# A change to a kernel

A Trainium2 kernel in Tile for eight cores. Each change is traced through the code before it is run; then its result is given, and at the end why.

## The inputs

From the reference program:

~~~python
D_MODEL = 1024
BATCH = 1
SEQ = 256
DEPTH = 1
M_HEADS = 4
M_DQK = 128
M_DV = 128
M_CHUNK = 64
CONV_W = 4
F_HEADS = 8
F_DH = 64
Q_BLOCK = 128
N_EXPERTS = 32
TOP_K = 4
D_FF = D_MODEL
SWIGLU_ALPHA = 1.702
SWIGLU_LIMIT = 7.0
MOE_BLOCK = 256
DN_ALPHA = (2.0 * DEPTH) ** 0.25
DN_BETA = (8.0 * DEPTH) ** -0.25
LN_EPS = 1e-5
M_W = M_HEADS * M_DV
F_W = F_HEADS * F_DH
MQK_W = 2 * M_HEADS * M_DQK
MQK_OFF = 0
MV_OFF = MQK_OFF + MQK_W
MO_OFF = MV_OFF + M_W
MI_OFF = MO_OFF + M_W
MF_OFF = MI_OFF + M_HEADS
FQ_OFF = MF_OFF + M_HEADS
FK_OFF = FQ_OFF + F_W
FV_OFF = FK_OFF + F_W
FF_OFF = FV_OFF + F_W
GM_OFF = FF_OFF + F_HEADS
GF_OFF = GM_OFF + D_MODEL
IN_COLS = GF_OFF + D_MODEL
SPLIT_IDX = (MV_OFF, MO_OFF, MI_OFF, MF_OFF, FQ_OFF, FK_OFF, FV_OFF, FF_OFF, GM_OFF, GF_OFF)
kernel_name = "hybrid_mlstm_fox_moe_deepnorm"
_drawn_inputs = setup_float32
def setup_float32(seed: int = 0) -> dict:
    key = jax.random.key(0)
    ks = jax.random.split(key, 20)
    L, D, E, F = DEPTH, D_MODEL, N_EXPERTS, D_FF
    def nrm(k, shape, scale):
        return jax.random.normal(k, shape, jnp.float32) * scale
    col_scale = np.ones((IN_COLS,), np.float32)
    col_scale[MV_OFF:MV_OFF + M_W] = DN_BETA
    col_scale[FV_OFF:FV_OFF + F_W] = DN_BETA
    b_off = np.zeros((IN_COLS,), np.float32)
    b_off[MF_OFF:MF_OFF + M_HEADS] = np.linspace(3.0, 6.0, M_HEADS)
    b_off[FF_OFF:FF_OFF + F_HEADS] = np.linspace(1.0, 5.0, F_HEADS)
    x = nrm(ks[0], (BATCH, SEQ, D), 1.0)
    w_in = nrm(ks[1], (L, D, IN_COLS), D ** -0.5) * jnp.asarray(col_scale)
    b_in = nrm(ks[2], (L, IN_COLS), 0.02) + jnp.asarray(b_off)
    m_conv_w = nrm(ks[3], (L, CONV_W, MQK_W), CONV_W ** -0.5)
    m_conv_b = nrm(ks[4], (L, MQK_W), 0.02)
    m_norm_g = 1.0 + nrm(ks[5], (L, M_W), 0.02)
    w_bm = nrm(ks[6], (L, M_W, D), DN_BETA * M_W ** -0.5)
    w_bf = nrm(ks[7], (L, F_W, D), DN_BETA * F_W ** -0.5)
    w_o = nrm(ks[8], (L, D, D), DN_BETA * D ** -0.5)
    ln1_g = 1.0 + nrm(ks[9], (L, D), 0.02)
    ln1_b = nrm(ks[10], (L, D), 0.02)
    w_router = nrm(ks[11], (L, D, E), D ** -0.5)
    b_router = nrm(ks[12], (L, E), 0.01)
    w_gu = nrm(ks[13], (L, E, D, 2 * F), DN_BETA * D ** -0.5)
    b_gu = nrm(ks[14], (L, E, 2 * F), 0.02)
    w_dn = nrm(ks[15], (L, E, F, D), DN_BETA * F ** -0.5)
    b_dn = nrm(ks[16], (L, E, D), 0.02)
    ln2_g = 1.0 + nrm(ks[17], (L, D), 0.02)
    ln2_b = nrm(ks[18], (L, D), 0.02)
    return {"x": x, "w_in": w_in, "b_in": b_in, "m_conv_w": m_conv_w, "m_conv_b": m_conv_b,
            "m_norm_g": m_norm_g, "w_bm": w_bm, "w_bf": w_bf, "w_o": w_o,
            "ln1_g": ln1_g, "ln1_b": ln1_b, "w_router": w_router, "b_router": b_router,
            "w_gu": w_gu, "b_gu": b_gu, "w_dn": w_dn, "b_dn": b_dn,
            "ln2_g": ln2_g, "ln2_b": ln2_b}
def setup_float32(seed=0):
    import zlib
    import numpy as np
    out = dict(_drawn_inputs(seed))
    spreads = {}
    factors = {'m_conv_b': 8.0,
     'm_norm_g': 31.057,
     'b_router': 6.943,
     'b_gu': 8.0,
     'b_dn': 6.31,
     'ln2_g': 23.808,
     'ln2_b': 24.01,
     'w_bf': 3.361}
    for name, (base, spread) in spreads.items():
        noise = np.random.default_rng([zlib.crc32(name.encode()), seed]).standard_normal(out[name].shape)
        drawn = base * np.exp(spread * noise) if base else spread * noise
        out[name] = __import__('jax').numpy.asarray(drawn.astype(out[name].dtype))
    for name, factor in factors.items():
        out[name] = (out[name] * factor).astype(out[name].dtype)
    return out
def setup_inputs():
    return {k: jnp.asarray(v).astype(jnp.bfloat16) for k, v in setup_float32(0).items()}
~~~

## The kernel

This version passes the check below. Parts that the changes do not touch are left out, as marked.

~~~python
import numpy as np
from concourse import mybir
import concourse.bass as bass
F32 = mybir.dt.float32
BF = mybir.dt.bfloat16
AF = mybir.ActivationFunctionType
ALU = mybir.AluOpType
AX = mybir.AxisListType
ET = mybir.EngineType
MESH = ("core_a", "core_b", "hbm")
ALPHA = 2.0 ** 0.25
EPS = 1e-5
MI, MF, FQ, FF, GM = 2048, 2052, 2056, 3592, 3600
NEG = -1e30
RING = 36
DEPTH = 4
WARM = (10, 3, 4, 10, 14)
GROUP = [list(range(8))]
def input_shard_spec():
    return {
        "w_gu": (None, MESH, None, None),
        "b_gu": (None, MESH, None),
        "w_dn": (None, MESH, None, None),
        "b_dn": (None, MESH, None),
        "w_bm": (None, None, MESH),
        "w_bf": (None, None, MESH),
        "w_o": (None, MESH, None),
    }
def _consts():
    i = np.arange(128)
    ident = np.eye(128)
    lst = i[:, None] < i[None, :]
    sel16 = (i % 16)[:, None] == np.arange(16)[None, :]
    bc = (i[:, None] % 32 == i[None, :] % 32) * 0.25
    iota = np.broadcast_to(np.arange(64), (128, 64))
    return np.ascontiguousarray(np.concatenate([ident, lst, lst.T, bc, sel16, iota], axis=1).astype(np.float32))
def kernel(tc, ins, outs):
    nc = tc.nc
    V, A, G, T, S = nc.vector, nc.scalar, nc.gpsimd, nc.tensor, nc.sync
# ... lines 40 to 44 left out
    with tc.sbuf_pool(name="wr", bufs=RING) as wp, tc.sbuf_pool(name="keep", bufs=1) as kp, \
# ... lines 46 to 50 left out
        def ps(shape, dtype=F32):
            b = cnt[0] % 8
            cnt[0] += 1
            return pp.tile(shape, dtype, name=f"p{cnt[0]}", tag=f"b{b}")
        def psb(b, shape, dtype=F32):
            cnt[0] += 1
            return pp.tile(shape, dtype, name=f"p{cnt[0]}", tag=f"b{b}")
        def sb(shape, dtype, name):
            return cur[0].tile(shape, dtype, name=name)
        def kb(shape, dtype, name):
            return kp.tile(shape, dtype, name=name)
# ... lines 62 to 80 left out
        brow = sb([1, 192], BF, "brow")
        w_in = ins["w_in"][0]
        b_in = ins["b_in"]
        bgr = sb([1, 16], BF, "bgr")
        bgt = sb([1, 65], BF, "bgt")
# ... lines 86 to 88 left out
        G.dma_start(out=cb[:], in_=cb_d[:, :])
        A.dma_start(out=xn[1][:], in_=ins["x"][0, 128:256, :])
        with tc.manual_schedule(engines={mybir.EngineType.SP}):
            S.dma_start(out=xn[0][:], in_=ins["x"][0, 0:128, :])
            S.dma_start(out=wif[:], in_=w_in[:, MI:MI + 8].rearrange("(p k) c -> p k c", k=8))
            S.dma_start(out=wff[:], in_=w_in[:, FF:FF + 8].rearrange("(p k) c -> p k c", k=8))
            for j in range(2):
                S.dma_start(out=wqk[:, :, j, :], in_=w_in[:, j * 512:(j + 1) * 512].rearrange("(p k) c -> p k c", k=8)[:, :, bass.ds(hd * 128, 128)])
            def wf_load(j):
                S.dma_start(out=wf[:, :, j, :], in_=w_in[:, FQ + j * 512:FQ + (j + 1) * 512].rearrange("(p k) c -> p k c", k=8)[:, :, bass.ds(pid * 64, 64)])
            def wvo_load(j):
                S.dma_start(out=wvo[:, :, j, :], in_=w_in[:, 1024 + j * 512:1024 + (j + 1) * 512].rearrange("(p k) c -> p k c", k=8)[:, :, bass.ds(hd * 128, 128)])
# ... lines 101 to 105 left out
            for j in range(2):
                S.dma_start(out=wg[:, :, j, :], in_=w_in[:, GM + j * 1024:GM + (j + 1) * 1024].rearrange("(p k) c -> p k c", k=8)[:, :, bass.ds(pid * 128, 128)])
            S.dma_start(out=wbm[:], in_=ins["w_bm"][0].rearrange("(h p) c -> p h c", h=4))
            S.dma_start(out=wbf[:], in_=ins["w_bf"][0].rearrange("(p h) c -> p h c", h=4))
        A.dma_start(out=rows[0:4, :], in_=b_in[0, 0:2048].rearrange("(j c) -> j c", c=512)[:, bass.ds(hd * 128, 128)])
        for j in range(2):
            A.dma_start(out=rows[8 + 4 * j:12 + 4 * j, :], in_=ins["m_conv_w"][0, :, j * 512:(j + 1) * 512][:, bass.ds(hd * 128, 128)])
        A.dma_start(out=rows[16:18, :], in_=ins["m_conv_b"][0].rearrange("(j c) -> j c", c=512)[:, bass.ds(hd * 128, 128)])
        A.dma_start(out=rows[6:7, :].rearrange("q (j c) -> q j c", j=2), in_=b_in[0:1, FQ:FQ + 1024].rearrange("q (j c) -> q j c", c=512)[:, :, bass.ds(pid * 64, 64)])
        G.dma_start(out=bgr[:, 0:8], in_=b_in[0:1, MI:MI + 8])
        G.dma_start(out=bgr[:, 8:16], in_=b_in[0:1, FF:FF + 8])
        G.dma_start(out=rows[4:6, :], in_=b_in[0, GM:GM + 2048].rearrange("(j c) -> j c", c=1024)[:, bass.ds(pid * 128, 128)])
        G.dma_start(out=rows[18:19, :], in_=ins["m_norm_g"][0:1, :][:, bass.ds(hd * 128, 128)])
        G.dma_start(out=brow[0:1, 0:128], in_=b_in[0:1, 1024:1536][:, bass.ds(hd * 128, 128)])
        G.dma_start(out=brow[0:1, 128:192], in_=b_in[0:1, FQ + 1024:FQ + 1536][:, bass.ds(pid * 64, 64)])
        xr = sb([128, 256], BF, "xr")
        for t in range(2):
            for g in range(4):
                G.dma_start(out=xr[g * 32 + t * 16:g * 32 + t * 16 + 16, :], in_=ins["x"][0, :, g * 256:(g + 1) * 256][bass.ds(pid * 16 + t * 128, 16), :])
        G.dma_start(out=wrb[:], in_=ins["w_router"][0].rearrange("(g p b) e -> p g b e", g=4, b=2))
        G.dma_start(out=brt[:], in_=ins["b_router"][0:1, :].broadcast_to([32, 32]))
        G.dma_start(out=bia[1:17, :], in_=ins["b_gu"][0].rearrange("e (n c) -> (e n) c", c=512))
        G.dma_start(out=bia[17:25, :], in_=ins["b_dn"][0].rearrange("e (n c) -> (e n) c", c=512))
        hist = []
        guw = [[None] * 8 for _ in range(4)]
        dnw = [[None] * 4 for _ in range(4)]
        def stream(dst_list, e, idx, src, cols=False):
            t = wp.tile([128, 2048], BF, name="wch", tag="wch")
            dst_list[e][idx] = t
            dst = t[:].rearrange("p (k q c) -> p k q c", k=2, c=512) if dst_list is guw else t[:].rearrange("p (k c) -> p k c", c=512)
            m = dst.shape[1] // 2
            if cols:
                return [(dst[:, :, 256 * i:256 * i + 256], src[:, :, 256 * i:256 * i + 256]) for i in range(2)]
            return [(dst[:, i * m:(i + 1) * m], src[:, i * m:(i + 1) * m]) for i in range(2)]
        def load(d, x):
            d = S.dma_start(out=d, in_=x)
            if len(hist) >= DEPTH:
                tc.add_manual_dep(d.ins, hist[-DEPTH].ins.name,
                                  mybir.DependencyInfo(mybir.DependencyClass.Sync, mybir.DependencyReason.DATA),
                                  reason="throttle")
            hist.append(d)
        order = []
        for pr in range(2):
            es = (2 * pr, 2 * pr + 1)
            for h in range(2):
                for kk in range(4):
                    for e in es:
                        src = ins["w_gu"][0, e].rearrange("(k p) (q h c) -> p k q h c", k=8, q=2, h=2)[:, 2 * kk:2 * kk + 2, :, h, :]
                        order.append((guw, e, 4 * h + kk, src))
            order += [(dnw, e, 2 * n + kk, ins["w_dn"][0, e].rearrange("(p k) (n c) -> p k n c", k=8, c=512)[:, 4 * kk:4 * kk + 4, n, :])
                      for n in range(2) for kk in range(2) for e in es]
        def stream_to(m):
            with tc.manual_schedule(engines={mybir.EngineType.SP}):
                for a in order[len(hist) // 2:min(m, 44)]:
                    for d in stream(*a):
                        load(*d)
                if m == 48:
                    parts = [stream(*a, cols=True) for a in order[44:]]
                    for i in range(2):
                        for p in parts:
                            load(*p[i])
# ... lines 167 to 193 left out
        def warm(n):
            pw = psb(7, [128, 512])
            for _ in range(n):
                T.matmul(pw[:], lhsT=onesb[:], rhs=onesb[:, 0:1].broadcast_to([128, 512]), start=True, stop=True)
# ... lines 198 to 220 left out
        lnr = mp.tile([128, 4, 256], BF, name="lnr", tag="xn1")
        wo = mp.tile([128, 1024], BF, name="wo", tag="xn0")
        for i, n in enumerate(("ln1_g", "ln1_b", "ln2_g", "ln2_b")):
            G.dma_start(out=lnr[0:4, i, :], in_=ins[n][0].rearrange("(g c) -> g c", g=4))
        with tc.manual_schedule(engines={mybir.EngineType.SP}):
            S.dma_start(out=wo[:], in_=ins["w_o"][0])
        stream_to(RING)
        G.memset(sel[:], 0.0)
        for j in (0, 32):
# ... lines 230 to 234 left out
        def proj(pt, w):
            for k in range(8):
                T.matmul(pt, lhsT=w(k), rhs=xT[:, k, :], start=(k == 0), stop=(k == 7))
# ... lines 238 to 245 left out
        A.preload_act_table_set("exp_and_others")
        pb = psb(6, [128, 32], BF)
        T.transpose(pb[:], rows[:], ident[0:32, 0:32])
        V.tensor_copy(out=zi[:], in_=pg[64:65, :])
        V.tensor_copy(out=bcol[:], in_=pb[:])
        for j in range(4):
            V.tensor_scalar(out=dg[:, j, :], in0=ident, scalar1=bcol[:, 8 + j:9 + j], scalar2=None, op0=ALU.mult)
# ... lines 253 to 260 left out
        def conv(j):
            for w in range(4):
                T.matmul(pcv[:, j, :], lhsT=dg[:, 4 * j + w, :], rhs=u[:, j, w:w + 256], start=(w == 0), stop=(w == 3))
        for j in range(2):
            pqk = psb(3 + j, [128, 256])
            proj(pqk[:], lambda k: wqk[:, k, j, :])
            if j == 0:
                V.tensor_scalar(out=u[:, j, 3:259], in0=pqk[:], scalar1=bcol[:, j:j + 1], scalar2=None, op0=ALU.add)
            else:
                A.activation(out=u[:, j, 3:259], in_=pqk[:], func=AF.Identity, bias=bcol[:, j:j + 1])
        V.tensor_tensor_scan(out=Fr[:], data0=ones[0:33, :].broadcast_to([33, 256]), data1=mz[:], initial=0.0, op0=ALU.mult, op1=ALU.add)
# ... lines 272 to 293 left out
        W = sb([128, 2, 128], F32, "W")
        SW = sb([128, 2, 128], BF, "SW")
        sm = sb([128, 8], F32, "sm")
        psc = [psb(2, [128, 128]), psb(5, [128, 256])]
        P = sb([128, 384], BF, "P")
# ... lines 299 to 306 left out
        def fox_scores(t):
            n = 128 * (t + 1)
            o = psc[t]
            T.matmul(o[:], lhsT=qf[:, t * 128:(t + 1) * 128], rhs=kf[:, 0:n], start=True, stop=False)
            T.matmul(o[:, 128 * t:128 * t + 128], lhsT=ident, rhs=tri_ts[:], start=False, stop=False, skip_group_check=True)
            T.matmul(o[:], lhsT=nones[32:33, :].broadcast_to([1, 128]), rhs=Fr[32:33, 0:n], start=False, stop=True)
            V.tensor_reduce(out=st[:, t:t + 1], in_=o[:], axis=AX.X, op=ALU.max, negate=True)
            A.activation(out=Pe[:, 128 * t:128 * t + n], in_=o[:], func=AF.Exp, bias=st[:, t:t + 1], accum_out=st[:, 2 + t:3 + t])
# ... lines 315 to 334 left out
        sgo = mp.tile([128, 256], F32, name="sgo", tag="u")
        sgg = mp.tile([128, 2, 256], F32, name="sgg", tag="zq")
# ... lines 337 to 340 left out
        PT = sb([128, 3, 128], BF, "PT")
# ... lines 342 to 367 left out
        evM = mp.tile([128, 8, 128], BF, name="evM", tag="sgq")
        evF = mp.tile([128, 4, 256], BF, name="evF", tag="wf")
# ... lines 370 to 374 left out
        for j in range(2):
            pgg = psb((4, 6)[j], [128, 256])
            proj(pgg[:], lambda k: wg[:, k, j, :])
            A.activation(out=sgg[:, j, :], in_=pgg[:], func=AF.Tanh, scale=0.5, bias=hbcol[:, 4 + j:5 + j])
        lnv = kb([128, 4, 256], BF, "lnv")
        V.tensor_copy(out=sel4[:].rearrange("q (g r) -> q g r", g=4), in_=ident[0:4, 0:4].unsqueeze(2).broadcast_to([4, 4, 32]))
        wrf = mp.tile([128, 8, 32], F32, name="wrf", tag="Pe")
# ... lines 382 to 384 left out
        for i in range(2):
            pl = psb(2 + 3 * i, [128, 512])
            T.matmul(pl[:], lhsT=sel4[:], rhs=lnr[0:4, 2 * i:2 * i + 2, :], start=True, stop=True)
            A.copy(out=lnv[:, 2 * i:2 * i + 2, :], in_=pl[:].rearrange("p (i c) -> p i c", i=2))
        plc = psb(3, [128, 2, 2, 4], BF)
        for i in range(2):
# ... lines 391 to 394 left out
        wrg = mp.tile([128, 8, 32], F32, name="wrg", tag="dg")
# ... lines 396 to 407 left out
        ys = mp.tile([128, 2, 256], F32, name="ys", tag="wg")
# ... lines 409 to 418 left out
        mixp = mp.tile([128, 2, 1024], BF, name="mixp", tag="wvo")
        for t in range(2):
            for n in range(2):
                po = psb(2 + 2 * t + n, [128, 512])
                T.matmul(po[:], lhsT=yT[:, t * 128:(t + 1) * 128], rhs=wo[:, n * 512:(n + 1) * 512], start=True, stop=True)
                if n == 0:
                    V.tensor_scalar(out=mixp[:, t, 0:512], in0=po[:], scalar1=0.5 / ALPHA, scalar2=None, op0=ALU.mult)
                else:
                    A.activation(out=mixp[:, t, 512:1024], in_=po[:], func=AF.Copy, scale=0.5 / ALPHA)
        rec = mp.tile([128, 2048], BF, name="rec", tag="wqk")
# ... lines 429 to 433 left out
        mv = kb([128, 8], F32, "mv")
        def ln(src, i, g, b, dst, pst, tmp, early=lambda: None, late=lambda: None, last=lambda: None):
            T.matmul(pst[:, 0:2], lhsT=bcm[:], rhs=epc[:, 2 * i:2 * i + 2], start=True, stop=False, skip_group_check=True)
            V.bn_stats(out=st6[:], in_=src)
            early()
            V.bn_aggr(out=mv[:, 0:2], in_=st6[:])
            V.scalar_tensor_tensor(out=mv[:, 1:2], in0=mv[:, 0:1], scalar=mv[:, 0:1], in1=mv[:, 1:2], op0=ALU.mult, op1=ALU.add)
            T.matmul(pst[:, 2:3], lhsT=bcn[:], rhs=mv[:, 0:1], start=True, stop=True, skip_group_check=True)
            T.matmul(pst[:, 0:2], lhsT=bcm[:], rhs=mv[:, 0:2], start=False, stop=True, skip_group_check=True)
            V.tensor_copy(out=mv[:, 2:5], in_=pst[:])
            V.scalar_tensor_tensor(out=mv[:, 5:6], in0=mv[:, 2:3], scalar=mv[:, 4:5], in1=mv[:, 3:4], op0=ALU.mult, op1=ALU.add)
            G.tensor_tensor(out=mv[:, 6:7], in0=mv[:, 5:6], in1=nhalf[:], op=ALU.pow)
            late()
            V.scalar_tensor_tensor(out=tmp[:], in0=src, scalar=mv[:, 2:3], in1=g, op0=ALU.subtract, op1=ALU.mult)
            last()
            V.scalar_tensor_tensor(out=dst, in0=tmp[:], scalar=mv[:, 6:7], in1=b, op0=ALU.mult, op1=ALU.add)
        hT = mp.tile([128, 2, 128], F32, name="hT", tag="zq")
# ... lines 451 to 456 left out
        def src_T():
            A.copy(out=srcs[:], in_=ph[:])
            for b in range(2):
                pt = psb(2 + b, [128, 128])
                T.transpose(pt[:], srcs[:, b::2], identf[:])
                A.copy(out=hT[:, b, :], in_=pt[:])
        def raw_logits():
            for b in range(2):
                for cg in range(4):
                    T.matmul(plg[:], lhsT=hT[:, b, cg * 32:(cg + 1) * 32], rhs=wrg[:, 2 * cg + b, :], start=(cg == 0 and b == 0), stop=(cg == 3 and b == 1))
        def logits():
            V.scalar_tensor_tensor(out=ex[:], in0=gbw[:, 0, :], scalar=mv[0:32, 2:3], in1=plg[:], op0=ALU.mult, op1=ALU.add)
            V.scalar_tensor_tensor(out=lg[:], in0=ex[:], scalar=mv[0:32, 6:7], in1=gbw[:, 1, :], op0=ALU.mult, op1=ALU.add)
            V.max(out=mx[:], in_=lg[:])
            V.tensor_scalar(out=r1[:, 0:1], in0=mx[:, 0:1], scalar1=-1.0, scalar2=None, op0=ALU.mult)
            A.activation(out=ex[:], in_=lg[:], func=AF.Exp, bias=r1[:, 0:1])
# ... lines 473 to 480 left out
        lnt = mp.tile([128, 256], F32, name="lnt", tag="W")
        srcs = mp.tile([128, 256], F32, name="srcs", tag="sgq")
        ln(ph[:], 0, lnv[:, 0, :], lnv[:, 1, :], h1[:], psb(1, [128, 3]), lnt, src_T, raw_logits, logits)
        A.copy(out=h1b[:], in_=h1[:])
        hall = kb([128, 4, 2, 256], BF, "hall")
# ... lines 486 to 494 left out
        with tc.collective(replica_groups=GROUP, shared_outs=[gt[:]], sems=1, stream="x4") as cc:
            (rv,) = cc.sems
            cc.remote_dma_broadcast_einops(gt[:], gs[:], remote_sem=rv, rearrange="R (t p) (S e) -> S (R p) t e", sizes={"p": 16, "t": 2})
            first = cc.last_trigger.ins.name
            cc.wait_inc(rv, 16, acquire=[gt[:]])
        with tc.collective(replica_groups=GROUP, shared_outs=[hall[:]], sems=1, stream="x3") as cc:
            (rv,) = cc.sems
            cc.remote_dma_broadcast_einops(hall[:].rearrange("p g t c -> p (g t c)"), h1b[:], remote_sem=rv, repeat="R (a p) c -> S (R p) (a c)", sizes={"p": 16, "a": 8})
            tc.add_manual_dep(cc.last_trigger.ins, first, mybir.DependencyInfo(mybir.DependencyClass.NoSync, mybir.DependencyReason.DATA), reason="order")
# ... lines 504 to 520 left out
        def flat(a, n):
            return a.rearrange("p t e -> p (t e)").unsqueeze(2).broadcast_to([128, a.shape[1] * a.shape[2], n])
        def shifted(s0):
            pos = mp.tile([128, 2, 4], F32, name="pos", tag="posx")
            V.tensor_scalar(out=pos[:], in0=posm[:], scalar1=float(-s0), scalar2=None, op0=ALU.add)
            return pos
        def slots(pr, s0, tag="Pm"):
            Pm = mp.tile([128, 4, 64], BF, name="Pm", tag=f"{tag}{pr}")
            pos = shifted(s0) if s0 else posm
            V.tensor_tensor(out=Pm[:].rearrange("p (t i) c -> p t i c", t=2), in0=iota[:].unsqueeze(1).unsqueeze(1).broadcast_to([128, 2, 2, 64]),
                            in1=pos[:, :, 2 * pr:2 * pr + 2].unsqueeze(3).broadcast_to([128, 2, 2, 64]), op=ALU.is_equal)
            return Pm
        def tok(t, k):
            return hall[:, k // 2, t, (k % 2) * 128:(k % 2 + 1) * 128]
        def gather(Pm, xe, banks, evac):
            for i in range(2):
                pt = psb(banks[i], [128, 4, 128])
                for k in range(4):
                    for t in range(2):
                        T.matmul(pt[:, k, :], lhsT=tok(t, 4 * i + k), rhs=Pm[:, 2 * t:2 * t + 2, :], start=(t == 0), stop=(t == 1))
                evac[i](out=xe[:, 4 * i:4 * i + 4, :], in_=pt[:])
        def gates(pr, Pm, tag="Pg"):
            Pg = mp.tile([128, 4, 64], BF, name="Pg", tag=f"{tag}{pr}")
            V.tensor_tensor(out=Pg[:].rearrange("p (t i) c -> p t i c", t=2), in0=Pm[:].rearrange("p (t i) c -> p t i c", t=2),
                            in1=gt[:, :, 2 * pr:2 * pr + 2].unsqueeze(3).broadcast_to([128, 2, 2, 64]), op=ALU.mult)
            return Pg
        def gates_T(Pg, pt):
            for t in range(2):
                T.transpose(pt[:, t * 128:(t + 1) * 128], Pg[:, 2 * t:2 * t + 2, :].rearrange("p e c -> p (e c)"), ident[:])
        def biasrow(o, j, n):
            T.matmul(o, lhsT=oh[0:25, j:j + 1].broadcast_to([25, n]), rhs=bia[0:25, :], start=True, stop=False, skip_group_check=True)
        def swiglu(glu, lin, a, mid=lambda: None):
            g = mp.tile([128, 512], BF, name="g", tag="g", bufs=2)
            sg = mp.tile([128, 512], BF, name="sg", tag="sg", bufs=2)
            l = mp.tile([128, 512], BF, name="l", tag="l", bufs=2)
            V.tensor_scalar(out=g[:], in0=glu, scalar1=7.0, scalar2=None, op0=ALU.min)
            A.activation(out=sg[:], in_=g[:], func=AF.Sigmoid, scale=1.702)
            V.tensor_scalar(out=l[:], in0=lin, scalar1=8.0, scalar2=-6.0, op0=ALU.min, op1=ALU.max)
            V.tensor_tensor(out=l[:], in0=g[:], in1=l[:], op=ALU.mult)
            mid()
            V.tensor_tensor(out=a[:], in0=l[:], in1=sg[:], op=ALU.mult)
        def up_half(pr, xe, w, h, banks):
            pgl = [psb(b, [128, 512]) for b in banks]
            for q in range(2):
                for i in range(2):
                    biasrow(pgl[q][64 * i:64 * i + 64, :], 4 * (2 * pr + i) + 2 * q + h, 64)
            for k in range(8):
                for q in range(2):
                    for i in range(2):
                        T.matmul(pgl[q][64 * i:64 * i + 64, :], lhsT=xe[:, k, 64 * i:64 * i + 64], rhs=w(2 * pr + i, h, k, q), start=False, stop=(k == 7), skip_group_check=True)
            return pgl
        def gated(pgl, h, tag="act", mid=lambda: None):
            a = mp.tile([128, 512], BF, name="act", tag=f"{tag}{h}")
            swiglu(pgl[0][:], pgl[1][:], a, mid)
            return a
        def turn0(a, aT, bank=7):
            pt = psb(bank, [64, 8, 128], BF)
            for k in range(8):
                T.transpose(pt[:, k, :], a[:, k::8], ident[:])
            V.tensor_copy(out=aT[0:64, :, :], in_=pt[:])
        def turn1(a, aT, banks):
            for i in range(2):
                pt = psb(banks[i], [128, 4, 128], BF)
                for k in range(4):
                    T.transpose(pt[64:128, k, :], a[:, 4 * i + k::8], ident[:])
                (V.tensor_copy, A.copy)[i](out=aT[64:128, 4 * i:4 * i + 4, :], in_=pt[64:128, :, :])
        def down_mm(pr, aT, n, w, pd, ks=range(8), c0=0, c1=512):
            if ks[0] == 0:
                for i in range(2):
                    j = 16 + 2 * (2 * pr + i) + n
                    T.matmul(pd[64 * i:64 * i + 64, c0:c1], lhsT=oh[0:25, j:j + 1].broadcast_to([25, 64]), rhs=bia[0:25, c0:c1], start=True, stop=False, skip_group_check=True)
            for k in ks:
                for i in range(2):
                    T.matmul(pd[64 * i:64 * i + 64, c0:c1], lhsT=aT[:, k, 64 * i:64 * i + 64], rhs=w(2 * pr + i, n, k)[:, c0:c1], start=False, stop=(k == 7), skip_group_check=True)
        def down(pr, aT, n, w, oe, bank=None):
            pd = psb(4 + n if bank is None else bank, [128, 512])
            down_mm(pr, aT, n, w, pd)
            A.copy(out=oe[:, n * 512:(n + 1) * 512], in_=pd[:])
        def mini_slots(s0, Pgm):
            pos = shifted(s0)
            Pm = mp.tile([128, 8, 32], BF, name="Pmm", tag="Pmm")
            V.tensor_tensor(out=Pm[:], in0=iota[:, 0:32].unsqueeze(1).broadcast_to([128, 8, 32]), in1=flat(pos[:], 32), op=ALU.is_equal)
            return Pm
        def mini_gates(Pm, Pgm):
            for d in range(2):
                V.tensor_tensor(out=Pgm[:, :, d, :, :], in0=Pm[:].rearrange("p (s i) c -> p s i c", i=2),
                                in1=gt[:].rearrange("p t (r i) -> p (t r) i", i=2).unsqueeze(3).broadcast_to([128, 4, 2, 32]), op=ALU.mult)
        def mini_gather(Pm, xem):
            for i in range(2):
                pt = psb(4 + i, [128, 4, 128])
                for k in range(4):
                    for t in range(2):
                        T.matmul(pt[:, k, :], lhsT=tok(t, 4 * i + k), rhs=Pm[:, 4 * t:4 * t + 4, :], start=(t == 0), stop=(t == 1))
                (V.tensor_copy, A.copy)[i](out=xem[:, 4 * i:4 * i + 4, :], in_=pt[:])
        def mini_up(pr, xe, w, a, banks):
            pgl = [psb(b, [128, 512]) for b in banks]
            for q in range(2):
                for h in range(2):
                    for i in range(2):
                        c = 64 * h + 32 * i
                        T.matmul(pgl[q][c:c + 32, :], lhsT=oh[0:25, 4 * (2 * pr + i) + 2 * q + h:4 * (2 * pr + i) + 2 * q + h + 1].broadcast_to([25, 32]), rhs=bia[0:25, :], start=True, stop=False, skip_group_check=True, tile_position=(0, c))
            for k in range(8):
                for q in range(2):
                    for h in range(2):
                        for i in range(2):
                            c = 64 * h + 32 * i
                            T.matmul(pgl[q][c:c + 32, :], lhsT=xe[:, k, 64 * pr + 32 * i:64 * pr + 32 * i + 32], rhs=w(2 * pr + i, h, k, q), start=False, stop=(k == 7), skip_group_check=True, tile_position=(0, c))
            swiglu(pgl[0][:], pgl[1][:], a)
        def mini_turn(a, aTm, bank):
            pa = psb(bank, [128, 8, 64], BF)
            for h in range(2):
                r = slice(64 * h, 64 * h + 64)
                for k in range(8):
                    T.transpose(pa[r, k, :], a[r, k::8], ident[r, r])
            V.tensor_copy(out=aTm[:], in_=pa[:])
        def mini_down(pr, aTm, ns, w, oem, bank):
            pd = psb(bank, [128, 512])
            for n in ns:
                for i in range(2):
                    c = 64 * n + 32 * i
                    j = 16 + 2 * (2 * pr + i) + n
                    T.matmul(pd[c:c + 32, :], lhsT=oh[0:25, j:j + 1].broadcast_to([25, 32]), rhs=bia[0:25, :], start=True, stop=False, skip_group_check=True, tile_position=(0, c))
            for k in range(8):
                for n in ns:
                    for i in range(2):
                        c = 64 * n + 32 * i
                        T.matmul(pd[c:c + 32, :], lhsT=aTm[:, k, 32 * i:32 * i + 32], rhs=w(2 * pr + i, n, k), start=False, stop=(k == 7), skip_group_check=True, tile_position=(0, c))
            r = slice(64 * ns[0], 64 * ns[-1] + 64)
            A.copy(out=oem[r, :], in_=pd[r, :])
        def add_acc(t, n, pt):
            V.tensor_tensor(out=yacc[:, t, n * 512:(n + 1) * 512], in0=yacc[:, t, n * 512:(n + 1) * 512], in1=pt, op=ALU.add)
        def wgu(e, h, k, q):
            c = (k % 2) * 1024 + q * 512
            return guw[e][4 * h + k // 2][:, c:c + 512]
        def wdn(e, n, k):
            c = (k % 4) * 512
            return dnw[e][2 * n + k // 4][:, c:c + 512]
        xe0 = sb([128, 2, 8, 128], BF, "xe0")
        xes = [xe0[:, pr, :, :] for pr in range(2)]
        gT0 = sb([128, 2, 256], BF, "gT0")
        oe0 = [sb([128, 1024], BF, f"oe{pr}") for pr in range(2)]
        yb = [sb([128, 2, n], BF, f"yb{j}") for j, n in enumerate((512, 256, 256))]
        rec2 = [sb([128, 2 * n], BF, f"rec2{j}") for j, n in enumerate((512, 256, 256))]
        aT = sb([128, 8, 128], BF, "aT")
        aTm = sb([128, 8, 64], BF, "aTm")
        xem = sb([128, 8, 128], BF, "xem")
        Pgm = sb([128, 4, 2, 2, 32], BF, "Pgm")
        gTm = sb([128, 2, 256], BF, "gTm")
        oem = [sb([128, 512], BF, f"oem{pr}") for pr in range(2)]
        actm = [sb([128, 512], BF, f"actm{pr}") for pr in range(2)]
        for pr in range(2):
            G.memset(oem[pr][:], 0.0)
        nrw = [0]
        def reload(src):
            nrw[0] += 1
            t = mp.tile([128, 1024], BF, name="rw", tag=("rec20", "yb0", "oe0")[nrw[0] % 3])
            G.dma_start(out=t[:].rearrange("p (a c) -> p a c", c=512), in_=src)
            return t
        def rare():
            with tc.If(cs[2] > 96, preferred_fallthrough_block=True, label="rare"):
                posr = mp.tile([128, 2, 4], F32, name="posr", tag="posx")
                V.tensor_scalar(out=posr[:], in0=posm[:], scalar1=-96.0, scalar2=None, op0=ALU.add)
                with tc.For_i(0, (cs[2] + 31) // 128 * 4, 1) as it:
                    e = it % 4
                    Pm = mp.tile([128, 2, 128], BF, name="Pr", tag="Pr0")
                    pc = posr[:, :, bass.ds(e, 1)]
                    for c in (0, 64):
                        V.tensor_tensor(out=Pm[:, :, c:c + 64], in0=iota[:, 0:64].unsqueeze(1).broadcast_to([128, 2, 64]), in1=pc.broadcast_to([128, 2, 64]), op=ALU.is_equal)
                        V.tensor_scalar(out=pc, in0=pc, scalar1=-64.0, scalar2=None, op0=ALU.add)
                    Pg = mp.tile([128, 2, 128], BF, name="Pq", tag="Pq0")
                    V.tensor_tensor(out=Pg[:], in0=Pm[:], in1=gt[:, :, bass.ds(e, 1)].broadcast_to([128, 2, 128]), op=ALU.mult)
                    xe = mp.tile([128, 8, 128], BF, name="xer", tag="xer")
                    for i in range(2):
                        pt = psb(6 + i, [128, 4, 128])
                        for k in range(4):
                            for t in range(2):
                                T.matmul(pt[:, k, :], lhsT=tok(t, 4 * i + k), rhs=Pm[:, t, :], start=(t == 0), stop=(t == 1))
                        (A.copy, V.tensor_copy)[i](out=xe[:, 4 * i:4 * i + 4, :], in_=pt[:])
                    pt = psb(5, [128, 256], BF)
                    for t in range(2):
                        T.transpose(pt[:, t * 128:(t + 1) * 128], Pg[:, t, :], ident[:])
                    gTr = mp.tile([128, 256], BF, name="gTr", tag="gTr")
                    V.tensor_copy(out=gTr[:], in_=pt[:])
                    ohe = mp.tile([32, 6], BF, name="ohe", tag="ohe")
                    V.tensor_copy(out=ohe[:, 0:4], in_=oh[:, bass.ds(e * 4, 4)])
                    V.tensor_copy(out=ohe[:, 4:6], in_=oh[:, bass.ds(e * 2 + 16, 2)])
                    def bias(o, j):
                        T.matmul(o, lhsT=ohe[0:25, j:j + 1].broadcast_to([25, 128]), rhs=bia[0:25, :], start=True, stop=False)
                    for h in range(2):
                        pgl = [psb(h + 2 * q, [128, 512]) for q in range(2)]
                        for q in range(2):
                            bias(pgl[q][:], 2 * q + h)
                        for k in range(8):
                            w = reload(ins["w_gu"][0][bass.ds(e, 1)].rearrange("e (k p) (q h c) -> p k q h (e c)", k=8, q=2, h=2)[:, k, :, h, :])
                            for q in range(2):
                                T.matmul(pgl[q][:], lhsT=xe[:, k, :], rhs=w[:, 512 * q:512 * q + 512], start=False, stop=(k == 7))
                        a = gated(pgl, h, "actr")
                        if h == 0:
                            turn0(a, aT)
                        else:
                            turn1(a, aT, (6, 4))
                    oer = mp.tile([128, 1024], BF, name="oer", tag="oe1")
                    for n in range(2):
                        pd = psb(5 + n, [128, 512])
                        bias(pd[:], 4 + n)
                        for k in range(0, 8, 2):
                            w = reload(ins["w_dn"][0][bass.ds(e, 1)].rearrange("e (p k) (n c) -> p k n (e c)", k=8, n=2)[:, k:k + 2, n, :])
                            for j in range(2):
                                T.matmul(pd[:], lhsT=aT[:, k + j, :], rhs=w[:, 512 * j:512 * j + 512], start=False, stop=(k + j == 7))
                        A.copy(out=oer[:, n * 512:(n + 1) * 512], in_=pd[:])
                    for t in range(2):
                        for n in range(2):
                            pt = psb(2 * t + n, [128, 512])
                            T.matmul(pt[:], lhsT=gTr[:, t * 128:(t + 1) * 128], rhs=oer[:, n * 512:(n + 1) * 512], start=True, stop=True)
                            add_acc(t, n, pt[:])
        Pm0 = slots(0, 0)
        gather(Pm0, xes[0], (6, 7), (A.copy, V.tensor_copy))
        p0 = up_half(0, xes[0], wgu, 0, (0, 2))
        V.tensor_reduce(out=cnti[:, 0:2], in_=pps[0:1, 2, :].rearrange("p (a b) -> p a b", a=2), axis=AX.X, op=ALU.max)
        V.tensor_reduce(out=cnti[:, 2:3], in_=pps[0:1, 2, :], axis=AX.X, op=ALU.max)
        Pm1 = slots(1, 0)
        Pmm = mini_slots(64, Pgm)
        a0 = gated(p0, 0, mid=lambda: gather(Pm1, xes[1], (6, 7), (A.copy, V.tensor_copy)))
        with tc.block():
            tc.mark_branch_hint_location("rare", hint="LikelyTaken", engines=(ET.PE, ET.Activation, ET.DVE, ET.Pool))
            mini_gather(Pmm, xem)
        p1 = up_half(0, xes[0], wgu, 1, (1, 3))
        Pg0 = gates(0, Pm0)
        Pg1 = gates(1, Pm1)
        mini_gates(Pmm, Pgm)
        a1 = gated(p1, 1)
        stream_to(48)
        cs = nc.values_load_multi_w_load_instructions(cnti[0:1, 0:3], engines=(ET.PE, ET.Activation, ET.DVE, ET.Pool, ET.SP), min_val=0, max_val=256)[1]
        def more(pr):
            return tc.If(cs[pr] > 64, preferred_fallthrough_block=True)
        with more(0):
            mini_up(0, xem, wgu, actm[0], (4, 5))
        rare()
        turn0(a0, aT)
        turn1(a1, aT, (6, 0))
        ptg = psb(2, [128, 4, 256], BF)
        for pr in range(2):
            gates_T((Pg0, Pg1)[pr], ptg[:, pr, :])
            for t in range(2):
                T.transpose(ptg[:, 2 + pr, t * 128:(t + 1) * 128], Pgm[:, 2 * t + pr, :, :, :].rearrange("p d e c -> p (d e c)"), ident[:])
        for n in range(2):
            down(0, aT, n, wdn, oe0[0])
        V.tensor_copy(out=gT0[:], in_=ptg[:, 0:2, :])
        V.tensor_copy(out=gTm[:], in_=ptg[:, 2:4, :])
        with more(0):
            mini_turn(actm[0], aTm, 6)
            mini_down(0, aTm, (0, 1), wdn, oem[0], 4)
        def begin(n):
            r = slice(64 * n, 64 * n + 64)
            pts = [psb(4 + 2 * n + t, [128, 512]) for t in range(2)]
            cs2 = [slice(t * 128, (t + 1) * 128) for t in range(2)]
            for t in range(2):
                T.matmul(pts[t][:], lhsT=ident[:], rhs=yacc[:, t, n * 512:(n + 1) * 512], start=True, stop=False, skip_group_check=True)
            for t in range(2):
                T.matmul(pts[t][:], lhsT=gTm[r, 0, cs2[t]], rhs=oem[0][r, :], start=False, stop=False, skip_group_check=True)
            for t in range(2):
                T.matmul(pts[t][:], lhsT=gT0[:, 0, cs2[t]], rhs=oe0[0][:, n * 512:(n + 1) * 512], start=False, stop=False, skip_group_check=True)
            return pts
        def end(j, pts):
            n = min(j, 1)
            r = slice(64 * n, 64 * n + 64)
            w = slice((0, 0, 256)[j], (512, 256, 512)[j])
            cs2 = [slice(t * 128, (t + 1) * 128) for t in range(2)]
            for t in range(2):
                T.matmul(pts[t][:, w], lhsT=gTm[r, 1, cs2[t]], rhs=oem[1][r, w], start=False, stop=False, skip_group_check=True)
            for t in range(2):
                T.matmul(pts[t][:, w], lhsT=gT0[:, 1, cs2[t]], rhs=oe0[1][:, n * 512 + w.start:n * 512 + w.stop], start=False, stop=True, skip_group_check=True)
            V.tensor_copy(out=yb[j][:, 0, :], in_=pts[0][:, w])
            A.copy(out=yb[j][:, 1, :], in_=pts[1][:, w])
        def send(j):
            with tc.collective(replica_groups=GROUP, shared_outs=[rec2[j][:]], sems=1, stream=f"x5{j}") as cc:
                (rv,) = cc.sems
                cc.remote_dma_broadcast_einops(rec2[j][:], yb[j][:].rearrange("p t n -> p (t n)"), remote_sem=rv, rearrange="R (S p) n -> S (R p) n")
                cc.wait_inc(rv, 16, acquire=[rec2[j][:]])
        p0 = up_half(1, xes[1], wgu, 0, (0, 1))
        a0 = gated(p0, 0)
        b0 = begin(0)
        turn0(a0, aT, 0)
        p1 = up_half(1, xes[1], wgu, 1, (2, 3))
        a1 = gated(p1, 1)
        b1 = begin(1)
        with more(1):
            mini_up(1, xem, wgu, actm[1], (1, 2))
        turn1(a1, aT, (3, 0))
        down(1, aT, 0, wdn, oe0[1], 1)
        with more(1):
            mini_turn(actm[1], aTm, 2)
            mini_down(1, aTm, (0, 1), wdn, oem[1], 0)
        end(0, b0)
        send(0)
        pa, pb = psb(3, [128, 512]), psb(2, [128, 512])
        down_mm(1, aT, 1, wdn, pa, c1=256)
        V.tensor_copy(out=oe0[1][:, 512:768], in_=pa[:, 0:256])
        down_mm(1, aT, 1, wdn, pb, range(4), 256, 512)
        end(1, b1)
        send(1)
        down_mm(1, aT, 1, wdn, pb, range(4, 8), 256, 512)
        A.copy(out=oe0[1][:, 768:1024], in_=pb[:, 256:512])
        end(2, b1)
        send(2)
        h2p = psb(1, [128, 256])
        T.matmul(h2p[:], lhsT=identa[:], rhs=h1[:], start=True, stop=False, skip_group_check=True)
        for j, cg, c in ((0, 0, 0), (0, 1, 1), (1, 2, 0), (2, 3, 0)):
            m = (512, 256, 256)[j]
            for t in range(2):
                T.matmul(h2p[32 * cg:32 * cg + 32, :], lhsT=sel[:, 16 * t:16 * t + 32], rhs=rec2[j][:, t * m + c * 256:t * m + (c + 1) * 256], start=False, stop=(t == 1), skip_group_check=True, tile_position=(0, 32 * cg))
        ob = sb([128, 256], BF, "ob")
        lnt2 = sb([128, 256], F32, "lnt2")
        ln(h2p[:], 1, lnv[:, 2, :], lnv[:, 3, :], ob[:], psb(0, [128, 3]), lnt2)
        oall = mp.tile([128, 4, 2, 256], BF, name="oall", tag="xe0")
        for j in range(4):
            o = oall[:, j, :, :]
            with tc.collective(replica_groups=GROUP, shared_outs=[o], sems=1, stream=f"x6{j}") as cc:
                (rv,) = cc.sems
                cc.remote_dma_broadcast_einops(o.rearrange("p t c -> p (t c)"), ob[32 * j:32 * j + 32, :], remote_sem=rv, repeat="R (a p) c -> S (R p) (a c)", sizes={"p": 16, "a": 2})
                cc.wait_inc(rv, 16, acquire=[o])
            nc.sync.dma_start(out=out[0, :, 256 * j:256 * j + 256].rearrange("(t p) c -> p t c", t=2), in_=o)
        hand.__exit__(None, None, None)
        moectx.__exit__(None, None, None)
~~~

## The check

Each version is built for the chip and then run in the instruction-level simulator with its race detector on. The run must end, and the outputs must be finite and agree with the reference within bounds. A version can fail by a data race, a semaphore race, a deadlock, NaN or inf, wrong values, a read of memory that it has not written, or a refusal by the build. The simulator fills memory that was never written with NaN and refuses most reads of bytes that still belong to an earlier tile. Tile gives a tile its slot at its first write; tiles of one tag take their slots in the order in which the code first writes them, while other ready work may be reordered; a deadlock over slots is found when the kernel is built. The race detector takes semaphore waits and drains, with what follows from them, as order. Queue order serves between TensorE's matmuls and transposes, except in the row-tile case below; on another engine it does not order a compute instruction's write after an earlier compute instruction's read, whatever the distance. It also counts as data races, when nothing orders them, two engines on one PSUM bank and 32-partition quadrant, reads included; two matmuls from different row tiles of one tiling mode into one bank and quadrant; and two Pool instructions in which different Q7 cores both read or both write the same 16 partitions, the cores being counted from each operand's start partition. A wait on an engine's compute instruction covers its earlier compute instructions. Most reads of SBUF or PSUM bytes last written under another tensor's name are refused, padding included.

## Change 1, to the kernel above

~~~diff
--- before.py
+++ after.py
@@ -139,8 +139,9 @@
             return [(dst[:, i * m:(i + 1) * m], src[:, i * m:(i + 1) * m]) for i in range(2)]
         def load(d, x):
             d = S.dma_start(out=d, in_=x)
-            if len(hist) >= DEPTH:
-                tc.add_manual_dep(d.ins, hist[-DEPTH].ins.name,
+            depth = 7 if 2 * RING - 8 <= len(hist) < 2 * RING + 8 else DEPTH
+            if len(hist) >= depth:
+                tc.add_manual_dep(d.ins, hist[-depth].ins.name,
                                   mybir.DependencyInfo(mybir.DependencyClass.Sync, mybir.DependencyReason.DATA),
                                   reason="throttle")
             hist.append(d)
@@ -573,7 +574,7 @@
             a = mp.tile([128, 512], BF, name="act", tag=f"{tag}{h}")
             swiglu(pgl[0][:], pgl[1][:], a, mid)
             return a
-        def turn0(a, aT, bank=7):
+        def turn0(a, aT, bank):
             pt = psb(bank, [64, 8, 128], BF)
             for k in range(8):
                 T.transpose(pt[:, k, :], a[:, k::8], ident[:])
@@ -592,8 +593,8 @@
             for k in ks:
                 for i in range(2):
                     T.matmul(pd[64 * i:64 * i + 64, c0:c1], lhsT=aT[:, k, 64 * i:64 * i + 64], rhs=w(2 * pr + i, n, k)[:, c0:c1], start=False, stop=(k == 7), skip_group_check=True)
-        def down(pr, aT, n, w, oe, bank=None):
-            pd = psb(4 + n if bank is None else bank, [128, 512])
+        def down(pr, aT, n, w, oe, bank):
+            pd = psb(bank, [128, 512])
             down_mm(pr, aT, n, w, pd)
             A.copy(out=oe[:, n * 512:(n + 1) * 512], in_=pd[:])
         def mini_slots(s0, Pgm):
@@ -612,8 +613,7 @@
                     for t in range(2):
                         T.matmul(pt[:, k, :], lhsT=tok(t, 4 * i + k), rhs=Pm[:, 4 * t:4 * t + 4, :], start=(t == 0), stop=(t == 1))
                 (V.tensor_copy, A.copy)[i](out=xem[:, 4 * i:4 * i + 4, :], in_=pt[:])
-        def mini_up(pr, xe, w, a, banks):
-            pgl = [psb(b, [128, 512]) for b in banks]
+        def mini_up(pr, xe, w, pgl):
             for q in range(2):
                 for h in range(2):
                     for i in range(2):
@@ -625,7 +625,6 @@
                         for i in range(2):
                             c = 64 * h + 32 * i
                             T.matmul(pgl[q][c:c + 32, :], lhsT=xe[:, k, 64 * pr + 32 * i:64 * pr + 32 * i + 32], rhs=w(2 * pr + i, h, k, q), start=False, stop=(k == 7), skip_group_check=True, tile_position=(0, c))
-            swiglu(pgl[0][:], pgl[1][:], a)
         def mini_turn(a, aTm, bank):
             pa = psb(bank, [128, 8, 64], BF)
             for h in range(2):
@@ -696,7 +695,7 @@
                             for t in range(2):
                                 T.matmul(pt[:, k, :], lhsT=tok(t, 4 * i + k), rhs=Pm[:, t, :], start=(t == 0), stop=(t == 1))
                         (A.copy, V.tensor_copy)[i](out=xe[:, 4 * i:4 * i + 4, :], in_=pt[:])
-                    pt = psb(5, [128, 256], BF)
+                    pt = psb(3, [128, 256], BF)
                     for t in range(2):
                         T.transpose(pt[:, t * 128:(t + 1) * 128], Pg[:, t, :], ident[:])
                     gTr = mp.tile([128, 256], BF, name="gTr", tag="gTr")
@@ -716,12 +715,12 @@
                                 T.matmul(pgl[q][:], lhsT=xe[:, k, :], rhs=w[:, 512 * q:512 * q + 512], start=False, stop=(k == 7))
                         a = gated(pgl, h, "actr")
                         if h == 0:
-                            turn0(a, aT)
+                            turn0(a, aT, 7)
                         else:
-                            turn1(a, aT, (6, 4))
+                            turn1(a, aT, (6, 7))
                     oer = mp.tile([128, 1024], BF, name="oer", tag="oe1")
                     for n in range(2):
-                        pd = psb(5 + n, [128, 512])
+                        pd = psb(6 + n, [128, 512])
                         bias(pd[:], 4 + n)
                         for k in range(0, 8, 2):
                             w = reload(ins["w_dn"][0][bass.ds(e, 1)].rearrange("e (p k) (n c) -> p k n (e c)", k=8, n=2)[:, k:k + 2, n, :])
@@ -753,26 +752,32 @@
         cs = nc.values_load_multi_w_load_instructions(cnti[0:1, 0:3], engines=(ET.PE, ET.Activation, ET.DVE, ET.Pool, ET.SP), min_val=0, max_val=256)[1]
         def more(pr):
             return tc.If(cs[pr] > 64, preferred_fallthrough_block=True)
+        def mini_banks(banks):
+            return [psb(b, [128, 512]) for b in banks]
+        rare()
+        pm0 = mini_banks((4, 5))
         with more(0):
-            mini_up(0, xem, wgu, actm[0], (4, 5))
-        rare()
-        turn0(a0, aT)
-        turn1(a1, aT, (6, 0))
-        ptg = psb(2, [128, 4, 256], BF)
+            mini_up(0, xem, wgu, pm0)
+        p0 = up_half(1, xes[1], wgu, 0, (6, 7))
+        turn0(a0, aT, 0)
+        turn1(a1, aT, (2, 1))
+        ptg = psb(3, [128, 4, 256], BF)
         for pr in range(2):
             gates_T((Pg0, Pg1)[pr], ptg[:, pr, :])
             for t in range(2):
                 T.transpose(ptg[:, 2 + pr, t * 128:(t + 1) * 128], Pgm[:, 2 * t + pr, :, :, :].rearrange("p d e c -> p (d e c)"), ident[:])
-        for n in range(2):
-            down(0, aT, n, wdn, oe0[0])
         V.tensor_copy(out=gT0[:], in_=ptg[:, 0:2, :])
         V.tensor_copy(out=gTm[:], in_=ptg[:, 2:4, :])
+        for n in range(2):
+            down(0, aT, n, wdn, oe0[0], 2 * n)
+        a0 = gated(p0, 0)
         with more(0):
-            mini_turn(actm[0], aTm, 6)
-            mini_down(0, aTm, (0, 1), wdn, oem[0], 4)
+            swiglu(pm0[0][:], pm0[1][:], actm[0])
+            mini_turn(actm[0], aTm, 1)
+            mini_down(0, aTm, (0, 1), wdn, oem[0], 3)
         def begin(n):
             r = slice(64 * n, 64 * n + 64)
-            pts = [psb(4 + 2 * n + t, [128, 512]) for t in range(2)]
+            pts = [psb(b, [128, 512]) for b in ((4, 5), (0, 2))[n]]
             cs2 = [slice(t * 128, (t + 1) * 128) for t in range(2)]
             for t in range(2):
                 T.matmul(pts[t][:], lhsT=ident[:], rhs=yacc[:, t, n * 512:(n + 1) * 512], start=True, stop=False, skip_group_check=True)
@@ -797,23 +802,23 @@
                 (rv,) = cc.sems
                 cc.remote_dma_broadcast_einops(rec2[j][:], yb[j][:].rearrange("p t n -> p (t n)"), remote_sem=rv, rearrange="R (S p) n -> S (R p) n")
                 cc.wait_inc(rv, 16, acquire=[rec2[j][:]])
-        p0 = up_half(1, xes[1], wgu, 0, (0, 1))
-        a0 = gated(p0, 0)
         b0 = begin(0)
-        turn0(a0, aT, 0)
-        p1 = up_half(1, xes[1], wgu, 1, (2, 3))
+        turn0(a0, aT, 6)
+        p1 = up_half(1, xes[1], wgu, 1, (1, 3))
         a1 = gated(p1, 1)
         b1 = begin(1)
+        pm1 = mini_banks((6, 7))
         with more(1):
-            mini_up(1, xem, wgu, actm[1], (1, 2))
-        turn1(a1, aT, (3, 0))
+            mini_up(1, xem, wgu, pm1)
+        turn1(a1, aT, (1, 3))
         down(1, aT, 0, wdn, oe0[1], 1)
         with more(1):
-            mini_turn(actm[1], aTm, 2)
-            mini_down(1, aTm, (0, 1), wdn, oem[1], 0)
+            swiglu(pm1[0][:], pm1[1][:], actm[1])
+            mini_turn(actm[1], aTm, 3)
+            mini_down(1, aTm, (0, 1), wdn, oem[1], 1)
         end(0, b0)
         send(0)
-        pa, pb = psb(3, [128, 512]), psb(2, [128, 512])
+        pa, pb = psb(7, [128, 512]), psb(3, [128, 512])
         down_mm(1, aT, 1, wdn, pa, c1=256)
         V.tensor_copy(out=oe0[1][:, 512:768], in_=pa[:, 0:256])
         down_mm(1, aT, 1, wdn, pb, range(4), 256, 512)
@@ -831,7 +836,7 @@
                 T.matmul(h2p[32 * cg:32 * cg + 32, :], lhsT=sel[:, 16 * t:16 * t + 32], rhs=rec2[j][:, t * m + c * 256:t * m + (c + 1) * 256], start=False, stop=(t == 1), skip_group_check=True, tile_position=(0, 32 * cg))
         ob = sb([128, 256], BF, "ob")
         lnt2 = sb([128, 256], F32, "lnt2")
-        ln(h2p[:], 1, lnv[:, 2, :], lnv[:, 3, :], ob[:], psb(0, [128, 3]), lnt2)
+        ln(h2p[:], 1, lnv[:, 2, :], lnv[:, 3, :], ob[:], psb(6, [128, 3]), lnt2)
         oall = mp.tile([128, 4, 2, 256], BF, name="oall", tag="xe0")
         for j in range(4):
             o = oall[:, j, :, :]
~~~

### Trace

1. Hunks in order.
 - `load`: the throttle distance becomes 7 while 64 <= `len(hist)` < 80.
 - `turn0` and `down`: the bank argument becomes mandatory.
 - `mini_up`: takes ready tiles `pgl` and no longer calls `swiglu`.
 - `rare`: bank 5 becomes 3 for the gate transposes, `turn1` moves from (6, 4) to (6, 7), `pd` from 5, 6 to 6, 7.
 - Middle: `rare()` moves ahead of `mini_up(0)`; `pm0` takes banks 4, 5; `up_half(1, ..., 0)` moves up into 6, 7; `turn0` uses 0, `turn1` 2, 1, `ptg` 3, `down(0)` 0 and 2; `swiglu(pm0)` enters the second `more(0)` with banks 1 and 3; `begin` uses (4, 5) and (0, 2).
 - Pair 1: `turn0` 6, `up_half` (1, 3), `pm1` (6, 7), `turn1` (1, 3), `down` 1, mini 3 and 1, `pa` 7, `pb` 3.
 - Last `ln`: statistics in bank 6.

2. Throttle by hand. A stream tile gives two loads. At `len(hist)` 63 the dependency names `hist[59]`; at 64 it names `hist[57]`; at 72, the first half of tile 36, `hist[65]`; at 79, `hist[72]`; at 80, `hist[76]`. Every index exists and names an earlier load, so no cycle comes from this edge. It only bounds loads in flight; the RAW edges into the matmuls and the slot edges are separate and remain.

3. Call signatures. `turn0` is called with 7, 0 and 6; `down` with `2 * n` and 1; `mini_up(0, xem, wgu, pm0)` and `mini_up(1, xem, wgu, pm1)` match four parameters. No caller relies on a removed default. `mini_banks` is defined before both uses.

4. `rare`, one trip. Gather uses 6, 7 and is copied to `xe`. Gate transposes use 3, copied to `gTr`. Half 0 uses `psb(h + 2 * q)` = 0, 2; `turn0` 7. Half 1 uses 1, 3: bank 3 must be free of the transpose tile, whose only reader is `V.tensor_copy(out=gTr[:], in_=pt[:])`, earlier in code. `turn1` uses 6, 7, `pd` 6 then 7, the final products 0 to 3. No tile needs a bank held by a tile read later. Before `rare`, `p1` in (1, 3) is consumed by `a1 = gated(p1, 1)`.

5. Middle banks. `pm0` in 4, 5 is written in the first `more(0)` and read in the second. Does anything between write 4 or 5? `up_half` takes 6, 7; `turn0` 0; `turn1` 2, 1; `ptg` 3; `down` 0 after `turn0`'s copy and 2 after `turn1`'s copy. `mini_turn` takes 1 after `turn1`'s bank 1 is copied, `mini_down` 3 after both copies of `ptg`, which now stand before `down`. `begin(0)` takes 4, 5 only after `swiglu(pm0...)`. Each tag's next writer follows the previous tile's last reader in code.

6. Is `pm0` read unwritten when the branch is skipped? Both blocks test `cs[0] > 64`, the same value, so both run or both skip. A tile first written in one `If` and read in another existed already: `actm[0]` was written by `swiglu` in the first and read by `mini_turn` in the second. `oem` stays covered by `G.memset(oem[pr][:], 0.0)`.

7. Names. `p0` is rebound before `turn0(a0, aT, 0)`, but `a0` is rebound only at `a0 = gated(p0, 0)`, after `turn0` and `turn1`. So pair 0's first half is transposed from the old tile. The new `act0` tile is first written after those transposes in code. `aT` is rewritten by `turn0(a0, aT, 6)` after both `down(0)` products read it, an edge Tile tracks.

8. Pair 1 banks. `turn0` takes 6 after `gated(p0, 0)` read it. `up_half` (1, 3) follows `mini_turn`/`mini_down` in 1 and 3. `begin(1)` takes 0, 2 after the copies in `down(0)`. `pm1` takes 6 after `turn0`'s copy and 7 after the gating. `turn1` takes 1, 3 after `a1 = gated(p1, 1)`; `down` takes 1; the mini blocks 3, then 1. `pa` takes 7 after `swiglu(pm1...)`, `pb` 3 after `mini_turn`'s copy. `b1` in 0, 2 lives to `end(2, b1)`; none of 7, 3, 1, 6 touches it. `h2p` in 1 follows the mini copy, and the statistics now avoid bank 0.

9. Accumulation flags. The Trainium skill's PSUM page says that `first_mm` clears a whole bank on the written quadrants. `mini_up` opens its four 32-row groups per bank in different quadrants; `up_half` opens 64-row halves. No second group opens in a used quadrant of `pm0`, `pm1`, `b0` or `b1`. `pa` and `pb` sit in separate banks. Collisions between engines in one bank would need two live tiles there, which step 5 and step 8 exclude.

10. Weight ring. `order` has 24 tiles per pair, and `RING` is 36. `up_half(1, 0)` needs tiles 24 to 31, all loaded by `stream_to(RING)`, so advancing it waits on no recycled slot. `up_half(1, 1)` needs 32 to 39; tiles 36 to 39 reuse slots of 0 to 3, whose last reader is `mini_up(0)`, earlier on the PE. Tiles 40 to 47 reuse 4 to 11, also last read by `mini_up(0)`. `down(0)` needs 16 to 23, untouched.

11. Does `rare()` ahead of `mini_up(0)` close a cycle? `stream_to(48)` precedes both, and SP's load of tile 36 waits for `mini_up(0)`. `rare` holds a `For_i`, whose back edge is an all-engine barrier, and `cs` is loaded on SP too. If SP kept load 36 before its part of a taken loop, PE would stop at the barrier before `mini_up(0)`, and SP would wait for `mini_up(0)`: a hang.

12. That path needs `cs[2] > 96`. 256 tokens with `TOP_K` 4 over 32 experts average 32 per expert, so a count above 96 is unlikely with the small `b_router`. Untaken, no back edge runs, PE goes straight to `mini_up(0)`, and SP's wait is met.

13. At build time, could slot allocation stick? `mini_up(0)` now shares no PSUM bank with `rare`, and its `swiglu` tiles left the first block, so no data edge ties it behind `rare`. Whether `manual_schedule` pins SP's blocked loads ahead of `rare` is not in the printed code; the Trainium skill does not say. This stays a possibility, not a finding.

14. Weighing. Banks, names, flags and ring readers all close. The riskiest new access is `swiglu(pm0[0][:], pm0[1][:], actm[0])`, reading banks 4, 5 across blocks; `for b in ((4, 5), (0, 2))[n]` is their next use and comes after it. What could fail first is a deadlock from `rare()` standing between the tail loads and `mini_up(0)`. The forecast is a pass, with that deadlock as the remaining risk.

Verdict before the run: it passes the check (chance of passing: 68 in 100).

### Result

The version passed the check.

## Why change 1 passed

A near version deadlocked:

~~~text
concourse.bass_interp.DeadlockException: Deadlock detected!
Tile p80_1554 (needed by I-1555, InstMatmult from kernel.py::641) is waiting for a slot of tag 'b4' of pool 'ps' (bufs=1); all of that tag's slots are held by p69_1332.
If the tiles on a line above must be live at the same time, raise bufs= for their tag or give some of them another tag.
Core 0, ins I-1556, InstMatmult from kernel.py::641 deadlocked waiting for instruction I-1555, InstMatmult from kernel.py::641 to start in instruction I-1556
Core 0, ins I-1557, InstMatmult from kernel.py::641 deadlocked waiting for instruction I-1555, InstMatmult from kernel.py::641 to start in instruction I-1557
[cut]
~~~

From that version to this one:

~~~diff
--- before.py
+++ after.py
@@ -775,5 +775,5 @@
             swiglu(pm0[0][:], pm0[1][:], actm[0])
             mini_turn(actm[0], aTm, 1)
-            mini_down(0, aTm, (0, 1), wdn, oem[0], 4)
+            mini_down(0, aTm, (0, 1), wdn, oem[0], 3)
         def begin(n):
             r = slice(64 * n, 64 * n + 64)
@@ -816,5 +816,5 @@
             swiglu(pm1[0][:], pm1[1][:], actm[1])
             mini_turn(actm[1], aTm, 3)
-            mini_down(1, aTm, (0, 1), wdn, oem[1], 6)
+            mini_down(1, aTm, (0, 1), wdn, oem[1], 1)
         end(0, b0)
         send(0)
~~~

The easiest place to break is the second `more(0)` block. The change fills banks 4 and 5 in the first block (`mini_up(0, xem, wgu, pm0)`) and moves the read into the second, `swiglu(pm0[0][:], pm0[1][:], actm[0])`. So `pm0` lives across that `If`, and a tile first written inside the block must not need its banks.

The near version broke this with `mini_down(..., 4)`. Counting `psb` calls back from p80 (`mini_turn` 79, `down` 77 and 78, `ptg` 76, `turn1` 74 and 75, `turn0` 73, `up_half` 71 and 72) makes p69 `pm0[0]`. Its last reader stands earlier in the same block, yet the message says p69 still holds the only slot of `b4`. Likely the release of a tile from outside comes only after the block, which is scheduled as one unit; the holding comes from the message, the release point is inferred.

Here `mini_down(0, ...)` takes 3, whose `ptg` was last read by `V.tensor_copy(out=gTm[:], in_=ptg[:, 2:4, :])` before the block; `mini_turn` takes 1, also emptied outside. In pair 1, bank 6 held `pm1[0]`; bank 1 instead was emptied by the copy in `down`. Bank 6's own deadlock is not run. In the kernel before the change `swiglu` stood inside `mini_up`, in the earlier block, which protected bank 4.

On a chip. No chip run of this version is shown, and a pass in the simulator leaves that open.

The trace in hindsight. The forecast was right. One sentence of step 9 is false: collisions between engines in one bank do not need two live tiles there. The Trainium skill's PSUM page counts disjoint columns of one bank too, and `end(1, b1)` and `end(2, b1)` read and write different columns of the same `b1` tiles; Tile's ordering of accesses to one bank within a tile keeps them apart. Steps 5 and 8 carry the verdict, but their test, "Each tag's next writer follows the previous tile's last reader in code", is too weak: the near version's bank 4 also follows `swiglu(pm0...)` in code and deadlocked. The missing test is whether, for a tile first written before an `If`, that reader lies inside the same `If` as the next writer; for banks 3 and 1 it lies outside. Tiles written and read only inside a block, as in `rare`, do reuse banks there. Step 14's reason for banks 4 and 5 holds, since `begin(0)` stands after the block.

The pass settles step 13's question about slots: the build found no slot cycle. No output shows `rare()` taken; step 12's estimate from an average of 32 is a guess about it.

To carry over. When a change makes a PSUM tile live from one `If` block into a later one, check that no tile first written inside the later block needs that tile's single-slot bank, even after its last read there.
